# A change to a kernel

A Trainium2 kernel in raw Bass. Each change is traced through the code before it is run; then its result is given, and at the end why.

## The inputs

From the reference program:

~~~python
D_MODEL = 1024
BATCH = 1
SEQ = 256
DEPTH = 2
N_MEM = 256
N_MIXERS = 2
D_MIX = D_MODEL
ML_HEADS = 4
ML_HEAD_DIM = 192
ML_WIDTH = ML_HEADS * ML_HEAD_DIM
ML_CHUNK = 64
RG_WIDTH = 768
RG_BLOCKS = 8
RG_BLOCK_DIM = RG_WIDTH // RG_BLOCKS
RG_CONV = 4
RG_C = 8.0
XA_HEADS = 4
XA_HEAD_DIM = 64
XA_WIDTH = XA_HEADS * XA_HEAD_DIM
PEER_HEADS = 8
PEER_KEYS = 128
PEER_EXPERTS = PEER_KEYS * PEER_KEYS
PEER_HALF = 128
PEER_QDIM = 2 * PEER_HALF
PEER_TOPK = 16
PEER_TOK_BLOCK = 128
DN_ALPHA = (2 * DEPTH) ** 0.25
DN_BETA = (8 * DEPTH) ** -0.25
LN_EPS = 1e-5
N_A = (DEPTH + 1) // 2
N_B = DEPTH // 2
ML_IN = 4 * ML_WIDTH + 2 * ML_HEADS + XA_WIDTH
RG_IN = 2 * RG_WIDTH + XA_WIDTH
A_PATTERNS = ((128, 1), (512, 4), (2048, 16))
A_GROUPS = 3
A_HEADS = 8
A_HEAD_DIM = 64
A_WIDTH = A_HEADS * A_HEAD_DIM
A_BLOCK = 128
M_HEADS = 16
M_Q_LORA = 256
M_KV_LORA = 128
M_NOPE = 64
M_ROPE = 32
M_V = 64
M_WIDTH = M_HEADS * M_V
ROPE_THETA = 10000.0
Q_BLOCK = 128
REL_BUCKETS = 32
def setup_inputs(seed=0):
    out = dict(first_inputs(seed))
    for name, value in second_inputs(seed + 1).items():
        if name != "x":
            out[name + "_2"] = value
    return out
def setup_inputs(seed=0):
    import zlib
    import numpy as np
    out = dict(_drawn_inputs(seed))
    spreads = {}
    factors = {'mlstm_norm_g': 8.0,
     'rglru_conv_b': 7.681,
     'rglru_b_a': 8.0,
     'rglru_b_x': 8.0,
     'ln1_b': 3.42,
     'peer_w_q': 7.468,
     'peer_subkeys': 7.425,
     'peer_u': 8.0,
     'peer_v': 7.449,
     'ln2_b': 3.536,
     'b_ada_2': 8.0,
     'norm_g_2': 8.0,
     'q_norm_g_2': 8.0,
     'kv_norm_g_2': 8.0,
     'rel_bias_2': 3.685,
     'final_norm_g_2': 5.678}
    for name, (base, spread) in spreads.items():
        noise = np.random.default_rng([zlib.crc32(name.encode()), seed]).standard_normal(out[name].shape)
        drawn = base * np.exp(spread * noise) if base else spread * noise
        out[name] = __import__('jax').numpy.asarray(drawn.astype(out[name].dtype))
    for name, factor in factors.items():
        out[name] = (out[name] * factor).astype(out[name].dtype)
    return out
~~~

## The kernel

This version passes the check below. Parts that the changes do not touch are left out, as marked.

~~~python
from contextlib import contextmanager
from itertools import islice
import concourse.bass as bass
import numpy as np
from concourse import mybir
F32 = mybir.dt.float32
I32 = mybir.dt.int32
U32 = mybir.dt.uint32
ALU = mybir.AluOpType
ACT = mybir.ActivationFunctionType
AX = mybir.AxisListType
P = 128
T = 256
# ... lines 14 to 24 left out
RG_G, RG_B = 8, 96
# ... lines 26 to 36 left out
LA_H, LA_NOPE, LA_ROPE, LA_V = 16, 64, 32, 64
LA_QK = LA_NOPE + LA_ROPE
# ... lines 39 to 55 left out
class Signal:
    def __init__(self, nc, name):
        self.sem = nc.alloc_semaphore(name)
        self.total = 0
    def claim(self, n):
        at = self.total
        self.total += n
        return at
class Chain:
    def __init__(self, eng, sem):
        self.eng, self.sem, self.base, self.steps = eng, sem, 0, 0
    def __call__(self, ins):
        self.steps += 1
        ins.then_inc(self.sem, 1)
        self.eng.wait_ge(self.sem, self.base + self.steps)
    @contextmanager
    def loop(self, count, per_turn):
        before = self.base + self.steps
        with self.eng.Fori(0, count) as i:
# ... lines 75 to 89 left out
        ktiles = sum(p[3] for p in parts)
        pieces = []
        if len(parts) == 1:
            w, row0, rows, k = parts[0]
            if k == 1:
                h = rows // 2
                pieces = [(w, row0 + i * h, h, 1, 0, i * h) for i in range(2)]
            else:
                h = k // 2
                pieces = [(w, row0, rows, h, 0, 0), (w, row0 + h * rows, rows, k - h, h, 0)]
        else:
            at = 0
            for w, row0, rows, k in parts:
                pieces.append((w, row0, rows, k, at, 0))
                at += k
        run = Run(self.total, count, cols, [(*p, col0) for p in pieces], ktiles)
        run.hold, self.hold = self.hold, None
        run.small_loads, self.small_loads = self.small_loads, None
        self.runs.append(run)
        self.total += count
        return run
def groups(eng, run, body):
    n, end = run.first, run.first + run.count
    while n < end and (n % RING or n < RING):
        body(n, n - run.first, n % RING, n // RING)
        n += 1
    turns = (end - n) // RING
    if turns >= 2:
        with eng.Fori(0, turns) as i:
            for s in range(RING):
                body(n + i * RING + s, (n - run.first) + i * RING + s, s, n // RING + i)
        n += turns * RING
    while n < end:
        body(n, n - run.first, n % RING, n // RING)
        n += 1
def program(nc, a, out, parts=None):
    place = [((nc.sbuf_base + 63) // 64) * 64]
    names = [0]
    def sb(shape, dt=F32, name="t"):
        names[0] += 1
        size = int(np.prod(shape[1:])) * 4
        t = nc.alloc_sbuf_tensor_at(f"{name}_{names[0]}", list(shape), dt, offset=place[0])
        place[0] += (size + 63) // 64 * 64
        assert place[0] <= nc.sbuf_usable_end, (name, place[0])
        return t
    def sig(name):
        return Signal(nc, name)
    psum = nc.alloc_psum_tensor("psum", [P, 8, 512], F32)
    ident = sb([P, P], name="ident")
    ones = sb([P, T], name="ones")
    iota16 = sb([P, PE_TOP], name="iota16")
    top = nc.sbuf_usable_end // 64 * 64 - 4 * 1024
    head_rows = nc.alloc_sbuf_tensor_at("head_rows", [ML_H, ML_H, P], F32, offset=top)
    causal_t = nc.alloc_sbuf_tensor_at("causal_t", [P, T], F32, offset=top + 2048)
    zeros = nc.alloc_sbuf_tensor_at("zeros", [P, T], F32, offset=top + 3072)
    causal = sb([P, T], name="causal")
    c_col = sb([P, KD], name="c")
    c_act = sb([P, KD], name="silu_c")
    exchange = sb([P, P], name="exchange")
    cosn = sb([P, 2, NT, HALF_ROPE], name="cos_sin")
    mod_cols = sb([P, DEPTH, 3, KD], name="norm_gain_shift_scale_columns")
    rms_st, rms_mv = sb([P, 2, 6], name="rms_stats"), sb([P, 2], name="rms_mean_var")
    rms_var, rms_tmp, rms_sd = (sb([P, 1], name=n) for n in ("rms_mean_square", "rms_step", "rms_inverse"))
    rms_diag = sb([P, P], name="rms_inverse_on_diagonal")
    ring = sb([P, RING, SLOT], name="ring")
    x = sb([P, NT, D], name="x")
    xT = sb([P, KD, T], name="xT")
    memT = sb([P, KD, T], name="memT")
    phase_start = place[0]
    second_start = phase_start - KD * T * 4
    weights = Weights(ring)
    landed = [sig(f"weights_landed_{s}") for s in range(RING)]
    half_done = [sig("products_half_0"), sig("products_half_1")]
    bank_read = [[sig(f"bank_{s}_{half}_read") for half in range(2)] for s in range(RING)]
    met = sig("stage_met")
    params_in = sig("params_landed")
    x_in, mem_in = sig("x_landed"), sig("mem_landed")
    condition_in, condition_ready = sig("condition_landed"), sig("condition_ready")
    x_turned, x_copied, mem_turned, mem_copied = (sig(n) for n in (
        "input_x_turned", "input_x_turns_on_chip", "mem_turned", "mem_turns_on_chip"))
# ... lines 170 to 175 stand in the diff
    gates_read = sig("gate_products_read")
    rel_in = sig("bias_tables_landed")
    rel_ready, rel_read, angles_ready = sig("bias_rows_ready"), sig("bias_rows_read"), sig("angles_ready")
    gates_reduced = sig("gate_exponents_reduced")
    gates_exped = sig("gate_exponentials_ready")
    scored = sig("scores_ready")
    biased = sig("biased_scores_and_max_ready")
    exped = sig("probabilities_ready")
    turned = sig("probabilities_transposed")
    copied = sig("transposed_probabilities_on_chip")
    attended = sig("attended_values_ready")
    gated = sig("gated_values_on_chip")
    latents_normed, key_ropes_in = sig("latents_normed"), sig("rotated_keys_spread")
    latents_turned, latents_copied = sig("latents_turned"), sig("turned_latents_on_chip")
    roped = sig("queries_rotated")
    mix_ready, mix_turned, mix_copied = sig("mix_of_tile_ready"), sig("mix_turned"), sig("turned_mix_on_chip")
    columns_turned, columns_ready = sig("gate_columns_turned"), sig("gate_columns_on_chip")
    sigmoid_ready = sig("output_sigmoid_ready")
    final_normed = sig("tile_of_output_ready")
    normed = sig("attention_output_written")
    stored = sig("output_stored")
    scratch_sem = sig("bias_rows_in_dram")
    skew_sem = sig("bias_tiles_landed")
    routed = sig("experts_chosen")
    gathered = [sig(f"expert_rows_landed_{s}") for s in range(ROWS)]
    keys_ranked, gates_weighed = sig("keys_ranked"), sig("gate_weights_ready")
    tile_var, tile_root, tile_normed = sig("tile_variance_ready"), sig("tile_root_ready"), sig("tile_normed")
    side_done, side_read = sig("unit_on_tensor_made"), [sig(f"unit_in_bank_{b}_read") for b in range(8)]
    first_norm_in = sig("first_norm_gain_and_shift_landed")
    norm_loaded, rg_loaded = sig("norm_gain_and_shift_landed"), sig("gate_matrices_landed")
    mod_summed = sig("modulation_partial_sums_ready")
    mod_cols_in, sums_read = sig("modulation_columns_landed"), sig("expert_sums_read")
    last_part = sig("last_product_first_part")
    rms_ready, rms_rooted, rms_inverted = sig("mean_square_ready"), sig("mean_square_rooted"), sig("rms_inverse_ready")
    rms_diagonal, rms_turned, h_ready = sig("rms_diagonal_ready"), sig("scaled_x_turned"), sig("layer_input_ready")
    channels_in = sig("channel_parameters_landed")
    lam_ready, lam_exped, past_kept = sig("lam_ready"), sig("lam_exped"), sig("last_inputs_kept")
    convolved, mixed, recurred = sig("inputs_convolved"), sig("cross_attention_written"), sig("states_gated")
    r_ready, i_ready, y_ready = sig("r_ready"), sig("i_ready"), sig("decay_exponents_ready")
    decayed, square_ready, rooted = sig("decays_ready"), sig("squares_ready"), sig("roots_ready")
    dotted = sig("dots_with_u")
    coefs = sig("coefficients_ready")
    added = sig("rows_of_v_added")
    key_scores = sig("key_scores_ready")
    key_scores_read = sig("key_scores_read")
    ada_in, ada_summed = sig("first_modulation_weights_landed"), sig("first_modulation_summed")
    ada_reduced, ada_added = sig("first_modulation_reduced"), sig("first_modulation_row_written")
    bias_landed, mod_stored = sig("b_ada_landed"), sig("modulation_row_in_dram")
    dve_chain_sem = nc.alloc_semaphore("vector_step")
    act_chain_sem = nc.alloc_semaphore("scalar_step")
    pool_chain_sem = nc.alloc_semaphore("pool_step")
    stages = []
    def stage(**engines):
        stages.append(engines)
    chains = {}
    def bank(slot, half):
        return psum[:, 2 * slot + half, :]
    def half_products(out, run, slot, half, kind, operand, blocks):
        w = weights.view(slot, run.ktiles, run.cols)
        ks = [(k, operand(k), k == 0, k == run.ktiles - 1) for k in range(run.ktiles)]
        if kind == "tokens":
            return [(out[:, 0:run.cols], o[:, half * P:(half + 1) * P], w[0:o.shape[0], k, :], first, last)
                    for k, o, first, last in ks]
        if kind == "row":
            c = run.cols // 2
            return [(out[0:1, 0:c], o, w[:, k, half * c:(half + 1) * c], first, last) for k, o, first, last in ks]
        return [(out[0:width, at:at + T], w[:, k, c0:c0 + width], o, first, last)
                for h, at, c0, width in blocks if h == half for k, o, first, last in ks]
    def product(pe, jobs, halves=(0, 1)):
        for run, kind, operand, blocks in jobs:
            def body(n, g, slot, turn, run=run, kind=kind, operand=operand, blocks=blocks):
                pe.wait_ge(landed[slot].sem, (turn + 1) * 32)
                for half in halves:
                    if not isinstance(n, int) or n >= RING:
                        pe.wait_ge(bank_read[slot][half].sem, turn)
                    for o, l, r, first, end in half_products(bank(slot, half), run, slot, half, kind, operand, blocks):
                        last = pe.matmul(o, l, r, start=first, stop=end)
                    last.then_inc(half_done[half].sem, 1)
            groups(pe, run, body)
    def read_out(eng, half, run, fn):
        def body(n, g, slot, turn):
            eng.wait_ge(half_done[half].sem, n + 1)
            fn(g, bank(slot, half)).then_inc(bank_read[slot][half].sem, 1)
        groups(eng, run, body)
    def read_both(eng, run, fn):
        def body(n, g, slot, turn):
            for half in range(2):
                eng.wait_ge(half_done[half].sem, n + 1)
                fn(g, half, bank(slot, half)).then_inc(bank_read[slot][half].sem, 1)
        groups(eng, run, body)
    def at(g, width):
        return bass.ds(g * width, width)
    def transpose_stage(pairs):
        base, base_out = moved.claim(len(pairs)), moved_out.claim(len(pairs))
        def tensor(pe):
            for j, (src, dst) in enumerate(pairs):
                rows = dst.shape[0]
                if j >= 8:
                    pe.wait_ge(moved_out.sem, base_out + j - 7)
                for t in range(NT):
                    last = pe.transpose(psum[0:rows, j % 8, t * P:(t + 1) * P], src(t), ident[:, :])
                last.then_inc(moved.sem, 1)
        def vector(dve):
            for j, (src, dst) in enumerate(pairs):
                dve.wait_ge(moved.sem, base + j + 1)
                dve.tensor_copy(dst, psum[0:dst.shape[0], j % 8, 0:T]).then_inc(moved_out.sem, 1)
# ... lines 282 to 307 left out
    def layer_norm_stage(gain, shift, beside={}):
# ... lines 309 to 311 left out
        a0, d0 = to_act.claim(1), to_dve.claim(1)
# ... lines 313 to 335 left out
    def rms_norm(src, dst, width, gain, sq, ss):
        a0, d0 = to_act.claim(1), to_dve.claim(1)
# ... lines 338 to 396 left out
    def load_mod_cols(eng, layer):
        eng.wait_ge(mod_stored.sem, 16 * (layer + 1))
        with nc.allow_non_contiguous_dma("small parameters"):
            eng.dma_start(mod_cols[:, layer, 0, :], a["norm_g_2"][layer].rearrange("(k p) -> p k", p=P))\
                .then_inc(mod_cols_in.sem, 16)
            for i in range(2):
                eng.dma_start(mod_cols[:, layer, 1 + i, :],
                              a["mod_scratch"][layer][i * D:(i + 1) * D].rearrange("(k p) -> p k", p=P))\
                    .then_inc(mod_cols_in.sem, 16)
    def load_mod_rows(eng, dst):
        eng.wait_ge(mod_stored.sem, 16)
        for i, src in enumerate((a["norm_g_2"][0], a["mod_scratch"][0][0:D], a["mod_scratch"][0][D:2 * D])):
            eng.dma_start(dst[:, i * P:(i + 1) * P], src.rearrange("(k p) -> k p", p=P)).then_inc(mod_cols_in.sem, 16)
# ... lines 410 to 414 left out
    def attention_stage(steps, scale, soft, prob, prob_t, small, beside=(), extra=None):
        n = len(steps)
        s0, b0, e0, t0, c0, o0, w0 = (q.claim(n) for q in (scored, biased, exped, turned, copied, attended, normed))
# ... lines 418 to 488 left out
        def vector(dve):
# ... lines 490 to 495 left out
            for j in range(n):
# ... lines 497 to 500 left out
                split = steps[j].get("split", lambda s: s)
                v(dve.tensor_tensor_reduce(
                    out=split(soft[:, j % 2, 0:w]), in0=split(bank_s(j)[:, 0:w]), in1=steps[j]["bias"], scale=scale,
# ... lines 504 to 511 left out
            def copy(j):
                w = steps[j]["width"]
                act.wait_ge(turned.sem, t0 + j + 1)
                if j >= 2:
                    act.wait_ge(attended.sem, o0 + j - 1)
                act.copy(prob_t[:, j % 2, 0:w], bank_t(j)[:, 0:w]).then_inc(copied.sem, 1)
                for i in complete[j]:
                    at_, g, half, _, read = halves[i]
                    act.wait_ge(half_done[half].sem, at_ + 1)
                    read(act, g, half, psum[:, 6 + half, :]).then_inc(bank_read[at_ % RING][half].sem, 1)
# ... lines 522 to 550 left out
    scratch_sem.claim(16)
# ... lines 552 to 649 left out
    def copy_input(eng, copy, which):
        for b in which:
            eng.wait_ge(x_turned.sem, b + 1)
# ... lines 653 to 661 left out
    def load_params(loads):
        params_in.claim(16 * len(loads))
# ... lines 664 to 683 left out
    class Modulation:
        def __init__(self, layer):
# ... lines 686 to 689 left out
            self.first = mod_summed.claim(6)
            bias_landed.claim(16)
            self.need = bias_landed.total
            mod_stored.claim(16)
# ... lines 694 to 736 left out
    class FirstModulation:
        def __init__(self, layer, weights_at):
# ... lines 739 to 742 left out
            bias_landed.claim(16)
            self.need = bias_landed.total
            mod_stored.claim(16)
# ... lines 746 to 799 left out
    def kv_jobs(layer, kmT, vm):
# ... lines 801 to 805 left out
        def scalar(act, both=False):
            read = read_both if both else lambda act, run, fn: read_out(act, 0, run, lambda g, b: fn(g, 0, b))
            read(act, rk, lambda g, h, b: act.copy(kmT[:, h, :], b[:, 0:T]))
            read(act, rv, lambda g, h, b: act.copy(vm[:, h, :], b[:, 0:XA_W]))
        def vector(dve):
            read_out(dve, 1, rk, lambda g, b: dve.tensor_copy(kmT[:, 1, :], b[:, 0:T]))
            read_out(dve, 1, rv, lambda g, b: dve.tensor_copy(vm[:, 1, :], b[:, 0:XA_W]))
        return jobs, scalar, vector
    def residual_product(parts, cols, operand):
# ... lines 815 to 817 left out
        def vector(dve):
            read_both(dve, run, lambda g, t, b: dve.scalar_tensor_tensor(
# ... lines 820 to 822 left out
    def mlstm_layer(layer):
        place[0] = phase_start
        w = a["mlstm_w_in"][layer // 2]
        qkT = sb([RG_B, 16, T], name="qkT")
# ... lines 827 to 877 left out
        a0, d0 = to_act.claim(2), to_dve.claim(2)
        def vector(dve):
# ... lines 880 to 886 left out
            read_out(dve, 1, rg, lambda g, b: dve.tensor_copy(xqT[:, :, :], two(b, P)))
# ... lines 888 to 918 left out
        def scalar(act):
# ... lines 920 to 931 left out
            read_out(act, 0, rg, gates)
# ... lines 933 to 939 left out
            for i in range(4):
                read_both(act, qk[i], lambda g, half, b, i=i: act.copy(qkT[:, 4 * i + 2 * half:4 * i + 2 * half + 2, :],
# ... lines 942 to 956 left out
        s0, b0, e0, w0, v0 = (q.claim(n) for q in (scored, biased, exped, normed, attended))
        a1, d1 = to_act.claim(1), to_dve.claim(1)
# ... lines 959 to 962 left out
        def o_read(eng, g, t):
            n = ro.first + g
            eng.wait_ge(bank_read[n % RING][t].sem, n // RING + 1)
        def tail_tensor(pe):
# ... lines 967 to 976 left out
            def scores(h):
                if h >= 2:
                    pe.wait_ge(normed.sem, w0 + h - 1)
                for s, off, width in spans:
                    for d in range(2):
                        last = pe.matmul(psum[:, h % 2, off:off + width], qkT[:, 8 + 2 * h + d, s * P:(s + 1) * P],
                                         qkT[:, 2 * h + d, s * P:T], start=(d == 0), stop=(d == 1))
# ... lines 984 to 1117 left out
        def out_product(pe, t, columns=(0, 1)):
            pe.wait_ge(mix_copied.sem, 2 * t + 2)
            for g in columns:
                n = r_out.first + g
                pe.wait_ge(landed[n % RING].sem, (n // RING + 1) * 32)
                if t == 0:
                    o_read(pe, g, 1)
                for o, l, r, first, end in half_products(out_bank(g, t), r_out, n % RING, t, "tokens",
                                                         lambda k: mixT[:, k, :], None):
                    last = pe.matmul(o, l, r, start=first, stop=end)
                last.then_inc(half_done[t].sem, 1)
                if t == 0 and g == 0:
                    turn_mix(pe, 1)
# ... lines 1131 to 1143 left out
        keep["first_end"] = (out_product, residual, all_read, first_read, tail_tensor, tail_vector, tail_scalar)
    keep = {}
    bias = nc.alloc_sbuf_tensor_at("bias_tiles", [P, DA_H, DA_G * T], F32, offset=second_start)
    skew_sem.claim(16 * DA_H)
# ... lines 1148 to 1158 left out
    def middle():
# ... lines 1160 to 1169 left out
        out_product, residual, out_read, first_read, tail_tensor, tail_vector, tail_scalar = keep.pop("first_end")
# ... lines 1171 to 1286 left out
        k0, kr0, ku0, i0 = (q.claim(C) for q in (key_scores, key_scores_read, keys_ranked, routed))
        a0, e0, w0 = (q.claim(C) for q in (gates_reduced, gates_exped, gates_weighed))
        d0, c0, ad0 = dotted.claim(slots), coefs.claim(slots // PAIR), added.claim(slots)
        g0 = [gathered[s].claim(16 * len(range(s, slots, ROWS))) for s in range(ROWS)]
# ... lines 1291 to 1324 left out
        done_at, read_at_bank, before = {}, {}, {}
# ... lines 1326 to 1414 left out
        def tensor(pe):
# ... lines 1416 to 1451 left out
            def block_used(ins, n, left):
                if left < 2:
                    ins.then_inc(half_done[1 - left].sem, 1)
                elif left < 4:
# ... lines 1456 to 1572 left out
            def out_products(t):
                pe.wait_ge(recurred.sem, t + 1)
                outs = [take(("out", t, half)) for half in range(2)]
                for i, run in enumerate(rout[t]):
# ... lines 1577 to 1582 left out
                    for at_ in range(2 * run.ktiles):
# ... lines 1584 to 1589 left out
                        elif kt == 1:
# ... lines 1591 to 1696 left out
            out_product(pe, 0)
# ... lines 1698 to 1704 left out
            out_product(pe, 1, (0,))
# ... lines 1706 to 1714 left out
            out_product(pe, 1, (1,))
# ... lines 1716 to 1750 left out
        x0 = exped.claim(NT)
# ... lines 1752 to 2267 left out
        b0 = biased.claim(NT)
        keep["stream"] = dict(pool=pool, tensor=tensor, vector=vector, scalar=scalar)
        weights.hold = (added.sem, ad0 + slots - 3)
    def second_layer(layer):
# ... lines 2272 to 2312 left out
        l0, lt0, lc0 = latents_normed.claim(1), latents_turned.claim(2), latents_copied.claim(2)
# ... lines 2314 to 2331 left out
        before = keep.pop("stream") if layer == 0 else keep.pop("layer_end")
# ... lines 2333 to 2367 left out
        def scalar(act):
            before["scalar"](act)
            if mod:
                mod.load_bias(act)
            rms_root(act, j0 + 1)
            rms_on_diagonal(act, j0 + 1)
            for g in range(rv_.count):
                n = rv_.first + g
                act.wait_ge(half_done[0].sem, n + 1)
                act.copy(vt[:, 0, at(g, 512)], value_bank(n, 0)).then_inc(bank_read[n % RING][0].sem, 1)
            load_norms(act)
            read_both(act, rz, lambda g, half, b: act.activation(az[:, 2 * half:2 * half + 2, :], two(b), ACT.Silu))
            for run, dst, first in rqk:
                read_out(act, 0, run, lambda g, b: act.copy(dst[:, first:first + 2, :], two(b)))
            if mod:
                mod.store(act)
            read_both(act, rc, lambda g, t, b: act.copy(lat[:, t, :], b[:, 0:416]))
            s1(act)
            s2(act)
            read_both(act, rmz, lambda g, half, b: act.activation(mz[:, 4 * g + 2 * half:4 * g + 2 * half + 2, :], two(b),
                                                                  ACT.Silu))
            if mod:
                load_mod_cols(act, 1)
        turned_at = 4 * layer
        def vector(dve):
            before["vector"](dve)
            rms_inverse(dve, j0 + 1)
            for half in range(2):
                dve.wait_ge(rms_turned.sem, turned_at + half + 1)
                ins = modulate(dve, j0 + 1, psum[:, 6 + half, :], half)
            ins.then_inc(h_ready.sem, 1)
            read_out(dve, 1, rv_, lambda g, b: dve.tensor_copy(vt[:, 1, at(g, 512)], b))
            if mod:
                mod.multiply(dve, 0)
            for i, (run, dst, first) in enumerate(rqk):
                if mod and i + 1 < len(rqk):
                    mod.multiply(dve, i + 1)
                if mod:
                    mod.add_bias(dve, i)
                read_out(dve, 1, run, lambda g, b: dve.tensor_copy(dst[:, first + 2:first + 4, :], two(b)))
            v = chains["vector"]
            dve.wait_ge(params_in.sem, need_norms)
            for t in range(NT):
                dve.wait_ge(bank_read[rc.first % RING][t].sem, rc.first // RING + 1)
            v1(dve)
            v2(dve)
            for t in range(NT):
                k1, k2 = (lat[:, t, 384 + i * HALF_ROPE:384 + (i + 1) * HALF_ROPE].unsqueeze(1) for i in range(2))
                r1, r2 = (rp[:, t, i * HALF_ROPE:(i + 1) * HALF_ROPE].unsqueeze(1) for i in range(2))
                ins = rope(dve, v, tmp_k, k1, k2, r1, r2, cosn[:, 0, t, :], cosn[:, 1, t, :], 1)
                if t == 0:
                    v(ins)
            ins.then_inc(latents_normed.sem, 1)
            for i, c in enumerate((slice(0, 2), slice(2, 3))):
                dve.wait_ge(latents_turned.sem, lt0 + i + 1)
                dve.tensor_copy(latT[:, c, :], psum[:, 6 + i, 0:(2 - i) * T].rearrange("p (c t) -> p c t", t=T))
        stage(**{**before, "tensor": tensor, "scalar": scalar, "vector": vector})
        def by_group(s):
            return s.rearrange("p (g k) -> p g k", g=DA_G)
        def head(t, p, i, g):
            return t[DA_D * i:DA_D * i + DA_D, 4 * g + p, :]
        def bias_of(p, t):
            both = [by_group(bias[:, 2 * p + i, :]) for i in range(2)]
            return both if t else [b[:, :, P:T] for b in both]
        rmz_last = weights.add([(w, 0, P, KD)], 6048, 512, 1)
        rm0 = weights.add([(w, 0, P, KD)], 6560, 512, 1)
        def read_gates(act, first):
            return lambda g, t, b: act.copy(mg[:, t, (g + first) * 512:(g + first + 1) * 512], b)
        place_of_attention = place[0]
        place[0] = at_phase
        vm = sb([P, NT, LA_W], name="la_v")
        merge_at = place[0]
        qkT = sb([LA_QK, 2, LA_H, T], name="la_qkT")
        tokens_at = place[0]
        qk = sb([P, NT, LA_H, LA_QK], name="la_q_or_k")
        tmp = sb([P, 4, LA_H, HALF_ROPE], name="rope_parts")
        need_latent, load_latent = load_params(
            [(out_gate[:, :], row(a["mod_scratch"][layer][2 * D:], P, D))]
            + ([(final_gain[:, :], row(a["final_norm_g_2"], P, D))] if layer == DEPTH - 1 else []))
        ruq = weights.add([(a["w_uq_2"][layer], 0, P, 2)], 0, 384, 4)
# ... lines 2448 to 2454 stand in the diff
        def beside_read(eng):
            for run in (rmz_last, rm0):
                n = run.first
                for half in range(2):
                    eng.wait_ge(bank_read[n % RING][half].sem, n // RING + 1)
        def tensor(pe):
            pe.wait_ge(biased.sem, ends["biased"])
            pe.wait_ge(copied.sem, ends["copied"])
            beside_read(pe)
            for n in range(ruq.first, ruq.first + ruq.count):
                pe.wait_ge(landed[n % RING].sem, (n // RING + 1) * 32)
                for t in range(NT):
                    pe.wait_ge(bank_read[n % RING][t].sem, n // RING)
                    if 2 * (n % RING) + t == 1:
                        pe.wait_ge(gated.sem, ends["gated"])
                    for o, l, r, first, end in half_products(bank(n % RING, t), ruq, n % RING, t, "tokens",
                                                             lambda k: latT[:, k, :], None):
                        last = pe.matmul(o, l, r, start=first, stop=end)
                    last.then_inc(half_done[t].sem, 1)
            pe.wait_ge(gated.sem, ends["gated"])
            product(pe, [(rukv, "tokens", lambda k: latT[:, 2, :], None)])
            pe.wait_ge(key_ropes_in.sem, kr + 1)
            for half in range(2):
                pe.wait_ge(bank_read[last_ukv % RING][half].sem, last_ukv // RING + 1)
# ... lines 2479 to 2486 stand in the diff
        def read_q(copy, t):
            return lambda g, b: copy(qk[:, t, bass.ds(g * 4, 4), :], b[:, 0:384].rearrange("p (h d) -> p h d", h=4))
        def split(copy, t):
            def fn(g, b):
                b4 = b.rearrange("p (h d) -> p h d", h=4)
# ... lines 2492 to 2509 stand in the diff
            for t in range(NT):
                ins = dve.tensor_copy(k_tok[:, t, :, LA_NOPE:], rp[:, t, :].unsqueeze(1).to_broadcast([P, LA_H, LA_ROPE]))
            ins.then_inc(key_ropes_in.sem, 1)
            read_out(dve, 1, ruq, read_q(dve.tensor_copy, 1))
            for half in range(2):
                dve.wait_ge(bank_read[last_uq % RING][half].sem, last_uq // RING + 1)
            for t in range(NT):
                q1, q2 = (qk[:, t, :, LA_NOPE + i * HALF_ROPE:LA_NOPE + (i + 1) * HALF_ROPE] for i in range(2))
                ins = rope(dve, v, tmp, q1, q2, q1, q2, cosn[:, 0, t, :], cosn[:, 1, t, :], LA_H)
# ... lines 2519 to 2526 stand in the diff
        place_of_projections, place[0] = place[0], place_of_attention
        pair_attention(4, lambda p, i, g: head(qT, p, i, g), lambda p, i, g: head(kT, p, i, g),
                       lambda p, i, g, c: vt[:, c, g * DA_W + (2 * p + i) * DA_D:g * DA_W + (2 * p + i + 1) * DA_D],
                       DA_G, float(DA_D) ** -0.5, bias_of, az, yaT,
                       beside=[(rmz_last, lambda act, g, half, b: act.copy(mz[:, 4 + 2 * half:6 + 2 * half, :], two(b)),
                                "features", four),
                               (rm0, lambda act, g, t, b: act.copy(mg[:, t, 0:512], b), "tokens", None)],
                       then=projections)
        place[0] = place_of_projections
        place[0] = tokens_at
        ymT = sb([P, KD, T], name="ymT")
        rm = weights.add([(w, 0, P, KD)], 6560 + 512, 512, 3)
        mask = causal[:, :].unsqueeze(1)
        mT = nc.alloc_sbuf_tensor_at(f"mergedT_{layer}", [P, KD, T], F32, offset=merge_at)
        ra = weights.add([(a["w_out_a_2"][layer], 0, P, 4)], 0, 512, 2)
        rb = weights.add([(a["w_out_b_2"][layer], 0, P, KD)], 0, 512, 2)
        ro = weights.add([(a["w_o_2"][layer], 0, P, KD)], 0, 512, 2)
        turn_banks = (6, 7, 2 * (rb.first % RING), 2 * (rb.first % RING) + 1)
        def merge(biased_all, copied_all, gated_all):
            gated_gates = to_dve.claim(1)
            m0, mo0 = moved.claim(4), moved_out.claim(4)
            def gates_read(eng):
                for n in range(rm.first, rm.first + rm.count):
                    for half in range(2):
                        eng.wait_ge(bank_read[n % RING][half].sem, n // RING + 1)
            def merge_products(pe, run, operand):
                for n in range(run.first, run.first + run.count):
                    pe.wait_ge(landed[n % RING].sem, (n // RING + 1) * 32)
                    for t in range(NT):
                        pe.wait_ge(bank_read[n % RING][t].sem, n // RING)
                        if 2 * (n % RING) + t == 1:
                            pe.wait_ge(gated.sem, gated_all)
                        for o, l, r, first, end in half_products(bank(n % RING, t), run, n % RING, t, "tokens", operand, None):
                            last = pe.matmul(o, l, r, start=first, stop=end)
                        last.then_inc(half_done[t].sem, 1)
            def turn_merged(pe, pair):
                for n in (rb.first + pair // 2,):
                    for t in range(NT):
                        pe.wait_ge(bank_read[n % RING][t].sem, n // RING + 1)
                for i in range(2):
                    c = 2 * pair + i
                    for t in range(NT):
                        last = pe.transpose(psum[:, turn_banks[pair], (2 * i + t) * P:(2 * i + t + 1) * P],
                                            mg[:, t, c * P:(c + 1) * P], ident[:, :])
                last.then_inc(moved.sem, 1)
            def tensor(pe):
                pe.wait_ge(biased.sem, biased_all)
                pe.wait_ge(copied.sem, copied_all)
                gates_read(pe)
                merge_products(pe, ra, lambda k: yaT[:, k, :])
                pe.wait_ge(gated.sem, gated_all)
# ... lines 2578 to 2584 stand in the diff
                act.activation(mg[:, :, :], mg[:, :, :], ACT.Sigmoid).then_inc(to_dve.sem, 1)
            def vector(dve):
                v = chains["vector"]
                dve.wait_ge(to_dve.sem, gated_gates + 1)
                read_both(dve, ra, lambda g, t, b: dve.tensor_tensor(
                    mg[:, t, at(g, 512)], mg[:, t, at(g, 512)], b, ALU.mult))
                for n in range(ra.first, ra.first + ra.count):
                    for t in range(NT):
                        dve.wait_ge(bank_read[n % RING][t].sem, n // RING + 1)
                def add_gated(g, t, b):
                    gated_b = mg[:, t, D + g * 512:D + (g + 1) * 512]
                    v(dve.tensor_tensor(gated_b, gated_b, b, ALU.mult))
                    return dve.tensor_tensor(mg[:, t, at(g, 512)], mg[:, t, at(g, 512)], gated_b, ALU.add)
                read_both(dve, rb, add_gated)
                for pair in range(4):
                    dve.wait_ge(moved.sem, m0 + pair + 1)
                    dve.tensor_copy(mT[:, 2 * pair:2 * pair + 2, :], two(psum[:, turn_banks[pair], :]))\
                        .then_inc(moved_out.sem, 1)
            return dict(tensor=tensor, scalar=scalar, vector=vector)
        def residual(dve, g, t):
            n = ro.first + g
            dve.wait_ge(half_done[t].sem, n + 1)
            cols = slice(g * 512, (g + 1) * 512)
            chains["vector"](dve.tensor_tensor(mg[:, t, cols], bank(n % RING, t), out_gate[:, cols], ALU.mult))
            ins = dve.tensor_tensor(x[:, t, cols], x[:, t, cols], mg[:, t, cols], ALU.add)
            ins.then_inc(bank_read[n % RING][t].sem, 1)
            dve.wait_ge(bank_read[n % RING][t].sem, n // RING + 1)
        def out_product(pe, g, t, turns_done=None, meanwhile=None):
            n = ro.first + g
            pe.wait_ge(landed[n % RING].sem, (n // RING + 1) * 32)
            pe.wait_ge(bank_read[n % RING][t].sem, n // RING)
            for k, (o, l, r, first, end) in enumerate(half_products(bank(n % RING, t), ro, n % RING, t, "tokens",
                                                                    lambda k: mT[:, k, :], None)):
                if meanwhile and k == 4:
                    meanwhile(pe)
                if meanwhile and k % 2 == 0:
                    pe.wait_ge(moved_out.sem, turns_done + k // 2 + 1)
                last = pe.matmul(o, l, r, start=first, stop=end)
            last.then_inc(half_done[t].sem, 1)
        pair_attention(KD, lambda p, i, g: qkT[:, 0, 2 * p + i, :], lambda p, i, g: qkT[:, 1, 2 * p + i, :],
                       lambda p, i, g, c: vm[:, c, (2 * p + i) * LA_V:(2 * p + i + 1) * LA_V],
                       1, float(LA_QK) ** -0.5, lambda p, t: [mask[:, :, (1 - t) * P:T]] * 2, mz, ymT,
                       beside=[(rm, lambda act, g, t, b: read_gates(act, 1)(g, t, b), "tokens", None)], then=merge)
        j1 = (layer + 1) * NT
        def last_product(pe):
            n = ro.first + 1
            w = weights.view(n % RING, KD, 512)
            for c in range(2):
                if c:
                    pe.wait_ge(bank_read[n % RING][1].sem, n // RING)
                out = bank(n % RING, 1) if c else psum[:, 6, :]
                for k in range(KD):
                    last = pe.matmul(out[:, 0:256], mT[:, k, P:T], w[:, k, c * 256:(c + 1) * 256], start=k == 0,
                                     stop=k == KD - 1)
                last.then_inc((half_done[1] if c else last_part).sem, 1)
        def last_residual(dve, c):
            v, n = chains["vector"], ro.first + 1
            signal, count = (half_done[1], n + 1) if c else (last_part, 1)
            dve.wait_ge(signal.sem, count)
            cols = slice(512 + c * 256, 512 + (c + 1) * 256)
            out = bank(n % RING, 1) if c else psum[:, 6, :]
            v(dve.tensor_tensor(mg[:, 1, cols], out[:, 0:256], out_gate[:, cols], ALU.mult))
            v(dve.tensor_tensor(x[:, 1, cols], x[:, 1, cols], mg[:, 1, cols], ALU.add))
            v(dve.bn_stats(last_st[:, 2 + c, :], x[:, 1, cols]))
        def last_mean_square(dve):
            v = chains["vector"]
            v(dve.bn_aggr(rms_mv[:, :], last_st[:, :, :].rearrange("p a b -> p (a b)")))
            v(dve.scalar_tensor_tensor(out=rms_var[:, :], in0=rms_mv[:, 0:1], scalar=rms_mv[:, 0:1], in1=rms_mv[:, 1:2],
                                       op0=ALU.mult, op1=ALU.add))
            dve.tensor_scalar(rms_var[:, :], rms_var[:, :], RMS_EPS, None, ALU.add).then_inc(rms_ready.sem, 1)
        if layer == DEPTH - 1:
            last_st = sb([P, 4, 6], name="last_stats")
        def tensor(pe):
            for t in range(NT):
                for g in range(2):
                    if (t, g) == (0, 0):
                        continue
                    if layer == DEPTH - 1 and (t, g) == (1, 1):
                        last_product(pe)
                        continue
                    out_product(pe, g, t)
# ... lines 2666 to 2711 left out
    def pair_attention(n, queries, keys, values, groups, scale, bias_of, z, y, beside=(), then=None):
        steps, G = 2 * n, groups
        s0, b0, e0 = (q.claim(steps) for q in (scored, biased, exped))
        p0, t0, c0 = (q.claim(2 * steps) for q in (normed, turned, copied))
        v0, g0 = attended.claim(n), gated.claim(n)
# ... lines 2717 to 2857 left out
            def copy(p, t):
                step = 2 * p + 1 - t
                for i in range(2):
                    act.wait_ge(turned.sem, t0 + 2 * step + i + 1)
                    dst = prob_t[:, i, :, P:3 * P] if t else prob_t[:, i, :, 0:P]
                    act.copy(dst, bank_t(step, i).rearrange("p (g k) -> p g k", g=G)).then_inc(copied.sem, 1)
# ... lines 2864 to 2887 left out
    def meet(eng, k):
        eng.drain().then_inc(met.sem, 1)
        eng.wait_ge(met.sem, 3 * (k + 1))
    with nc.Block() as block:
        @block.sync
        def _(sp):
            sp.dma_start(x[:, :, :], a["x"][0].rearrange("(t p) d -> p t d", p=P)).then_inc(x_in.sem, 16)
            for run in weights.runs:
# ... lines 2896 to 2899 left out
                def body(n, g, slot, turn, run=run):
# ... lines 2901 to 2906 left out
                    elif n >= RING:
# ... lines 2908 to 2971 left out
~~~

## The check

Each version is built for the chip and then run in the instruction-level simulator with its race detector on. The run must end, and the outputs must be finite and agree with the reference within bounds. A version can fail by a data race, a semaphore race, a deadlock, NaN or inf, wrong values, a read of memory that it has not written, or a refusal by the build. The simulator fills memory that was never written with NaN and refuses most reads of bytes that still belong to an earlier tile.

## Change 1, to the kernel above

~~~diff
--- before.py
+++ after.py
@@ -170,6 +170,7 @@
     pool_ready = sig("pool_constants_ready")
     moved = sig("transposed_on_tensor")
     moved_out = sig("transposed_read_by_vector")
+    moved_by_scalar = sig("transposed_read_by_scalar")
     to_act = sig("vector_result_for_scalar")
     to_dve = sig("scalar_result_for_vector")
     to_pe = sig("vector_result_for_tensor")
@@ -2448,7 +2449,7 @@
         rukv = weights.add([(a["w_ukv_2"][layer], 0, P, 1)], 0, 512, 4)
         k_tok = mg[:, :, 512:2 * D].rearrange("p t (h d) -> p t h d", h=LA_H)
         turns = [(k_tok, 1, h) for h in range(LA_H)] + [(qk, 0, h) for h in range(LA_H)]
-        m0, mo0 = moved.claim(len(turns)), moved_out.claim(len(turns))
+        m0, mo0, ms0 = moved.claim(len(turns)), moved_out.claim(len(turns) // 2), moved_by_scalar.claim(len(turns) // 2)
         kr, qr = key_ropes_in.claim(1), roped.claim(1)
         last_uq, last_ukv = ruq.first + ruq.count - 1, rukv.first + rukv.count - 1
         ends = {}
@@ -2479,8 +2480,10 @@
             for j, (tok, i, h) in enumerate(turns):
                 if j == LA_H:
                     pe.wait_ge(roped.sem, qr + 1)
-                if j >= 8:
-                    pe.wait_ge(moved_out.sem, mo0 + j - 7)
+                if j >= 8 and j % 2:
+                    pe.wait_ge(moved_out.sem, mo0 + j // 2 - 3)
+                elif j >= 8:
+                    pe.wait_ge(moved_by_scalar.sem, ms0 + j // 2 - 3)
                 for t in range(NT):
                     last = pe.transpose(psum[0:LA_QK, j % 8, t * P:(t + 1) * P], tok[:, t, h, :], ident[:, :])
                 last.then_inc(moved.sem, 1)
@@ -2492,18 +2495,19 @@
                 copy(k_tok[:, t, bass.ds(g * 4, 4), 0:LA_NOPE], b4[:, :, 0:LA_NOPE])
                 return copy(vm[:, t, at(g, 256)].rearrange("p (h d) -> p h d", h=4), b4[:, :, LA_NOPE:])
             return fn
-        def copy_turn(eng, copy, j):
+        def copy_turn(eng, copy, j, signal):
             tok, i, h = turns[j]
             eng.wait_ge(moved.sem, m0 + j + 1)
-            copy(qkT[:, i, h, :], psum[0:LA_QK, j % 8, 0:T]).then_inc(moved_out.sem, 1)
+            copy(qkT[:, i, h, :], psum[0:LA_QK, j % 8, 0:T]).then_inc(signal.sem, 1)
         def scalar(act):
             load_latent(act)
             beside_read(act)
             act.activation(mz[:, 4:KD, :], mz[:, 4:KD, :], ACT.Silu)
             act.wait_ge(gated.sem, ends["gated"])
             read_out(act, 0, ruq, read_q(act.copy, 0))
-            read_out(act, 0, rukv, split(act.copy, 0))
-            read_out(act, 1, rukv, split(act.copy, 1))
+            read_both(act, rukv, lambda g, t, b: split(act.copy, t)(g, b))
+            for j in range(0, len(turns), 2):
+                copy_turn(act, act.copy, j, moved_by_scalar)
             act.wait_ge(params_in.sem, need_latent)
         def vector(dve):
             v = chains["vector"]
@@ -2519,8 +2523,8 @@
                 if t == 0:
                     v(ins)
             ins.then_inc(roped.sem, 1)
-            for j in range(len(turns)):
-                copy_turn(dve, dve.tensor_copy, j)
+            for j in range(1, len(turns), 2):
+                copy_turn(dve, dve.tensor_copy, j, moved_out)
         def projections(biased_all, copied_all, gated_all):
             ends.update(biased=biased_all, copied=copied_all, gated=gated_all)
             return dict(tensor=tensor, scalar=scalar, vector=vector)
@@ -2578,7 +2582,7 @@
                 merge_products(pe, rb, lambda k: ymT[:, k, :])
                 turn_merged(pe, 0)
                 turn_merged(pe, 1)
-                out_product(pe, 0, 0, m0, lambda pe: (turn_merged(pe, 2), turn_merged(pe, 3)))
+                out_product(pe, 0, 0, mo0, lambda pe: (turn_merged(pe, 2), turn_merged(pe, 3)))
                 pe.wait_ge(moved_out.sem, mo0 + 4)
             def scalar(act):
                 gates_read(act)
~~~

### Trace

1. The diff, hunk by hunk.
 - Hunk 1 adds the semaphore `moved_by_scalar`.
 - Hunk 2 keeps 32 for `moved`, cuts the `moved_out` claim to 16, and claims 16 of `moved_by_scalar` (base `ms0`).
 - Hunk 3 changes PE's reuse wait on bank `j % 8`: odd j waits on `moved_out`, even j on `moved_by_scalar`.
 - Hunk 4 gives `copy_turn` a signal argument. It turns two `read_out` passes over `rukv` into one `read_both`, and adds 16 even turns on ScalarE.
 - Hunk 5 leaves 16 odd turns on VectorE.
 - Hunk 6 passes `mo0` instead of `m0` to the first `out_product` of `merge`.

2. Counts. `turns` holds `LA_H` = 16 key turns and 16 query turns, 32 in all. `range(0, 32, 2)` has 16 members and each increments `moved_by_scalar` once. `range(1, 32, 2)` has 16 and each increments `moved_out` once. Both match their claims, and layer 1 starts with `ms0` = 16.

3. Does PE's wait name the right earlier copy?
 - j=8 reuses bank 0, read by turn 0, the first scalar copy. `8 // 2 - 3` = 1.
 - j=9 reuses bank 1, read by turn 1, the first vector copy. `9 // 2 - 3` = 1.
 - j=20 reuses bank 4 from turn 12, the seventh even turn. 10 - 3 = 7.
 - j=30 needs turn 22, the twelfth even one, and 15 - 3 = 12.
 - j=31 needs turn 23, the twelfth odd one, and 15 - 3 = 12.

 Every wait is exact. Each semaphore has only one engine incrementing it in this phase, so no other increment can meet the wait.

4. Bank conflicts. ScalarE reads banks 0, 2, 4, 6 and VectorE reads 1, 3, 5, 7, so the two readers never share a bank. PE's write of turn j+8 follows the reader of turn j by step 3. The reader of turn j follows PE through `eng.wait_ge(moved.sem, m0 + j + 1)`, whose increment rides on the last transpose. The PSUM page asks for ordering by bank, and this provides it.

5. Can the reordered `rukv` reads hang? PE's `product` issues half 0 then half 1 of each group, with a reuse wait on each half's `bank_read`. ScalarE now waits `half_done[0] >= n+1`, reads, then waits `half_done[1] >= n+1`, reads, for each of four groups. That is PE's own order. A reused slot needs an earlier group's reads: ScalarE has issued its own before it asks for the new group, and VectorE reads half 1 of the `ruq` groups without waiting for `rukv`. The arguments fit: `read_both` calls `fn(g, half, b)`, the lambda takes `g, t, b`, and `split(act.copy, t)` returns `fn(g, b)`. The final copy into `vm` is returned and carries the `bank_read` increment.

6. Do the key transposes still follow the whole of `k_tok`? PE waits for both halves of `last_ukv`. The last half-1 read is the last `rukv` instruction on ScalarE, and the half-0 read of that group precedes it. ScalarE's queue is strict FIFO, and both increments ride on engine instructions. Earlier groups' tokens for both halves precede these reads, as before. The rotary columns are covered by `pe.wait_ge(key_ropes_in.sem, kr + 1)`. Closed.

7. Is there a cycle between the three engines during the turns? PE issues turns 0 to 7, then j=8 waits for scalar turn 0. ScalarE reaches it after `rukv`, needing only `moved` at 1. At j=9 PE waits for vector turn 1, and VectorE arrives there after the rope. The rope needs `bank_read` of `last_uq` for both halves: half 0 comes from ScalarE's earlier `read_out(act, 0, ruq, ...)`, half 1 from VectorE itself. Neither needs a later turn. At j=16 PE waits on `roped`, incremented before any vector turn. ScalarE may sit at turn 8 while VectorE finishes the rope, yet nothing in the rope waits for it. The chain ends at turn 31 without a cycle.

8. New writer of `qkT`: could ScalarE now write it too early? The old copies all came after VectorE's rope, while scalar turn 0 may overlap it. The rope touches `qk`, `tmp` and `cosn`. `qk` and `tmp` are allocated after `qkT`, starting at `tokens_at`, and `cosn` is persistent, so all are disjoint from it. VectorE's work before the key ropes is ordered through `key_ropes_in` → PE → `moved`. The attention that may have used these bytes is ordered too, because PE waits on `biased`, `copied` and `gated` before the transposes, and ScalarE itself waits on `ends["gated"]`. `vm` sits before `qkT` and is separate. The two engines write different `(i, h)` planes.

9. Operand legality. ScalarE copies fp32 PSUM `[96, 256]` to SBUF `[96, 256]`. The PSUM page permits ScalarE to read it, and the row is 1 KiB inside one bank. ScalarE already makes copies of this kind in `pair_attention`.

10. Who makes the next attention wait for all of `qkT`? PE has no wait after turn 31 in either version, and the second `pair_attention` begins its own stage. `meet` drains an engine, increments `met`, and waits for three engines. If it stands between stages, it covers ScalarE's copies as it covered VectorE's. The loop calling it is left out. The scalar stage ending in `act.wait_ge(params_in.sem, need_latent)`, for a buffer VectorE reads later, fits such a boundary.

11. Semaphore bases after the phase. `moved` and `moved_out` used to be claimed in equal numbers, so `m0` equalled `mo0` in `merge`. Now `moved` runs 16 ahead after layer 0 and 32 ahead after layer 1's projections. `out_product` waits `moved_out.sem >= turns_done + k // 2 + 1`. With `m0` it would have asked for 16 too many, but hunk 6 passes `mo0`. At k=0 it wants `mo0 + 1`, at k=2 `mo0 + 2`, and `meanwhile` issues pairs 2 and 3 at k=4 before the wait for `mo0 + 3`. At k=6 it wants `mo0 + 4`. VectorE increments four times. `turn_merged` uses no base, and vector uses `m0` with `moved`, which is correct.

12. Other printed users: `transpose_stage` takes `base` for `moved` and `base_out` for `moved_out` separately. Any similar mix of bases in left-out lines cannot be judged. One more semaphore is added against the 256 on the core, of which some are reserved, and the printed declarations appear below that limit.

13. Weighing. No printed line yields a fault. The riskiest new access is ScalarE's write of even `qkT` planes and its consumption by PE in the next stage. Its start is closed by `eng.wait_ge(moved.sem, m0 + j + 1)`, its bank reuse by the `moved_by_scalar` wait, and its end by the drain in `meet`, whose call site is unseen. The one dependent base is adjusted. The forecast is a pass, with the remaining doubt on the unseen stage loop and unseen users of `moved_out`.

Verdict before the run: it passes the check (chance of passing: 90 in 100).

### Result

The version passed the check.

## Why change 1 passed

A near version deadlocked:

~~~text
DeadlockException: Deadlock detected!
simulate(): machine quiescent with 23 timeline(s) still parked — deadlock:
  Core 0: PE waits for DVE, DVE waits for PE.
  Core 0: PE is stuck at I-6096 (Matmult, kernel.py:2626): transposed_read_by_vector (Sem123) is 18 and must be >= 33. DVE I-15169 (TensorCopy, kernel.py:2605) would add 1, but DVE is stuck at it; 21 more instructions would add to it.
  Core 0: DVE is stuck at I-15169 (TensorCopy, kernel.py:2605): transposed_on_tensor (Sem122) is 34 and must be >= 35. PE I-6106 (Matmult, kernel.py:2573) would add 1, but comes 8 instructions after I-6096, where PE is stuck; 37 more instructions would add to it.
[cut]
~~~

From that version to this one:

~~~diff
--- before.py
+++ after.py
@@ -2583,5 +2583,5 @@
                 turn_merged(pe, 0)
                 turn_merged(pe, 1)
-                out_product(pe, 0, 0, m0, lambda pe: (turn_merged(pe, 2), turn_merged(pe, 3)))
+                out_product(pe, 0, 0, mo0, lambda pe: (turn_merged(pe, 2), turn_merged(pe, 3)))
                 pe.wait_ge(moved_out.sem, mo0 + 4)
             def scalar(act):
~~~

The easiest place to break was the first `out_product` of `merge`. It waits on `moved_out` with `turns_done + k // 2 + 1`, so its base must be a `moved_out` base.

The old claims of `moved` and `moved_out` were equal in the printed code, so passing `m0` was harmless. The change claims 32 of `moved` but only 16 of `moved_out`, because VectorE now copies only the odd turns. The bases then separate, and `out_product(pe, 0, 0, mo0, ...)` keeps the wait right.

The near version passes `m0`, and that argument is its only difference. Its message fits layer 0 with `m0` = 32 and `mo0` = 16. At k=0 PE demanded 32 + 0 + 1 = 33, while `moved_out` stood at 18: 16 turns plus pairs 0 and 1. VectorE needed `moved` at 35 for pair 2 and saw 34. The transposes of pairs 2 and 3 run in `meanwhile` at k=4, behind PE's blocked wait, so neither engine could move.

With `mo0` PE wants 17 at k=0 and 18 at k=2. It issues both pairs at k=4, then wants 19, and wants 20 at k=6. VectorE supplies all four. The rule comes from the code: a wait's base must agree with the count of the semaphore waited on, and a base claimed from another semaphore does so only while the two count in step.

The trace in hindsight. The forecast was right. Step 11 decided it, by separating the two bases and walking k = 0, 2, 4 and 6.

Step 11 is false in "it would have asked for 16 too many" as a general count. That holds in layer 0; in layer 1 `m0` is 68 and `mo0` 36, so it would be 32 too many. Step 7 is false in "ScalarE may sit at turn 8 while VectorE finishes the rope". PE issues turn 8 after scalar turn 0 and stops at j=9, so ScalarE can finish turn 8 and is held at turn 10.

Steps 10 and 12 rested partly on left-out lines. The pass settles for the simulator that the stage boundary orders `qkT` and that no unseen use of the bases broke; it settles nothing about the chip.

To carry over. When a change moves part of one semaphore's increments to another, recheck every later wait whose base was claimed from a different semaphore that used to count in step with it.
